# A change to a kernel

A Trainium2 kernel in raw Bass. Each change is traced through the code before it is run; then its result is given, and at the end why.

## The inputs

From the reference program:

~~~python
D_MODEL = 1024
BATCH = 1
SEQ = 1024
DEPTH = 1
CHUNK = 64
D_MIX = D_MODEL
M_HEADS = 4
M_WIDTH = D_MIX // 2
M_HEAD_DIM = M_WIDTH // M_HEADS
CONV_K = 4
A_HEADS = 4
A_WIDTH = D_MIX - M_WIDTH
A_VDIM = A_WIDTH // A_HEADS
A_QKDIM = A_VDIM // 2
D_IN = 4 * M_WIDTH + 2 * M_HEADS + 3 * A_WIDTH
N_BUCKETS = 32
MAX_DISTANCE = 128
Q_BLOCK = 128
N_EXPERTS = 32
TOP_K = 4
D_FF = D_MODEL
SWIGLU_LIMIT = 7.0
SWIGLU_ALPHA = 1.702
EXPERT_BLOCK = 128
EPS = 1e-5
kernel_name = "hybrid_mlstm_diffattn_moe_block"
_drawn_inputs = setup_inputs
def setup_inputs(seed: int = 0) -> dict:
    key = jax.random.key(seed)
    ks = jax.random.split(key, 24)
    f32 = jnp.float32
    nrm = lambda k, s, sc: jax.random.normal(k, s, f32) * sc
    gate_b = jnp.concatenate([
        nrm(ks[5], (DEPTH, M_HEADS), 0.1),
        3.0 + 3.0 * jax.random.uniform(ks[6], (DEPTH, M_HEADS), f32)], axis=-1)
    return {
        "x": jax.random.normal(ks[0], (BATCH, SEQ, D_MODEL), f32),
        "rel_bias": nrm(ks[1], (N_BUCKETS, A_HEADS), 0.5),
        "norm1_g": 1.0 + nrm(ks[2], (DEPTH, D_MODEL), 0.02),
        "w_in": nrm(ks[3], (DEPTH, D_MODEL, D_IN), D_MODEL ** -0.5),
        "conv_w": nrm(ks[4], (DEPTH, CONV_K, 2 * M_WIDTH), CONV_K ** -0.5),
        "conv_b": nrm(ks[7], (DEPTH, 2 * M_WIDTH), 0.01),
        "gate_b": gate_b,
        "mlstm_norm_g": 1.0 + nrm(ks[8], (DEPTH, M_WIDTH), 0.02),
        "lam_q1": nrm(ks[9], (DEPTH, A_QKDIM), 0.1),
        "lam_k1": nrm(ks[10], (DEPTH, A_QKDIM), 0.1),
        "lam_q2": nrm(ks[11], (DEPTH, A_QKDIM), 0.1),
        "lam_k2": nrm(ks[12], (DEPTH, A_QKDIM), 0.1),
        "diff_norm_g": 1.0 + nrm(ks[13], (DEPTH, A_VDIM), 0.02),
        "w_out": nrm(ks[14], (DEPTH, D_MIX, D_MODEL), D_MIX ** -0.5),
        "norm2_g": 1.0 + nrm(ks[15], (DEPTH, D_MODEL), 0.02),
        "router_w": nrm(ks[16], (DEPTH, D_MODEL, N_EXPERTS), D_MODEL ** -0.5),
        "router_b": nrm(ks[17], (DEPTH, N_EXPERTS), 0.01),
        "w_gu": nrm(ks[18], (DEPTH, N_EXPERTS, D_MODEL, 2 * D_FF), D_MODEL ** -0.5),
        "b_gu": nrm(ks[19], (DEPTH, N_EXPERTS, 2 * D_FF), 0.01),
        "w_down": nrm(ks[20], (DEPTH, N_EXPERTS, D_FF, D_MODEL), D_FF ** -0.5),
        "b_down": nrm(ks[21], (DEPTH, N_EXPERTS, D_MODEL), 0.01),
        "final_g": 1.0 + nrm(ks[22], (D_MODEL,), 0.02),
    }
def setup_inputs(seed=0):
    import zlib
    import numpy as np
    out = dict(_drawn_inputs(seed))
    spreads = {}
    factors = {'conv_b': 3.311, 'lam_k1': 4.294, 'b_gu': 8.0, 'b_down': 8.0, 'final_g': 2.824}
    for name, (base, spread) in spreads.items():
        noise = np.random.default_rng([zlib.crc32(name.encode()), seed]).standard_normal(out[name].shape)
        drawn = base * np.exp(spread * noise) if base else spread * noise
        out[name] = __import__('jax').numpy.asarray(drawn.astype(out[name].dtype))
    for name, factor in factors.items():
        out[name] = (out[name] * factor).astype(out[name].dtype)
    return out
~~~

## The kernel

This version passes the check below. Parts that the changes do not touch are left out, as marked.

~~~python
from contextlib import ExitStack
import numpy as np
import concourse.bass as bass
from concourse import mybir
F32 = mybir.dt.float32
F32R = mybir.dt.float32r
I32 = mybir.dt.int32
U32 = mybir.dt.uint32
ACT = mybir.ActivationFunctionType
ALU = mybir.AluOpType
X = mybir.AxisListType.X
P = 128
SEQ = 1024
D_MODEL = 1024
NT = SEQ // P
# ... lines 16 to 18 left out
QKD = 64
CONV_K = 4
N_BUCKETS = 32
MAX_DISTANCE = 128
CHUNK = 64
N_REL = 3 * P - 1
# ... lines 25 to 28 left out
N_EXPERTS = 32
# ... lines 30 to 33 left out
ds = bass.ds
class Steps:
    def __init__(self, sem, per=1, credit=0):
        self.sem, self.per, self.credit = sem, per, credit
    def at(self, turn, k):
        return turn * self.per + (self.credit + k)
# ... lines 40 to 59 left out
def constants():
    f = np.float32
    p = np.arange(P)
    tables = {
# ... lines 64 to 73 left out
        "route_consts": {
            "before": (p[:, None] < p[None, :]).astype(f),
            "upto": (p[:, None] <= p[None, :]).astype(f),
            "unused": np.broadcast_to(np.stack([np.arange(2 * P) + SEQ, np.zeros(2 * P)], axis=1).reshape(1, -1).astype(f), (P, 4 * P)),
            "expert": np.broadcast_to(np.arange(N_EXPERTS, dtype=f), (P, N_EXPERTS)),
            "region": np.broadcast_to(np.arange(N_EXPERTS, dtype=f) * SEQ, (P, N_EXPERTS)),
            "index": np.broadcast_to(np.arange(64, dtype=f), (P, 64)),
            "pick": (p[:, None] % N_EXPERTS == np.arange(N_EXPERTS)[None, :]).astype(f),
# ... lines 82 to 84 left out
    arrays, at = {}, {}
    for table, c in tables.items():
        at[table], n = {}, 0
        for name, v in c.items():
            at[table][name] = (n, n + v.shape[1])
            n += v.shape[1]
        arrays[table] = np.ascontiguousarray(np.concatenate([v.astype(f) for v in c.values()], axis=1))
# ... lines 92 to 117 left out
def norm_and_project(nc, k):
    S = k.steps
# ... lines 120 to 140 left out
    low = S("u_low")
# ... lines 142 to 156 left out
    with ExitStack() as c:
# ... lines 158 to 160 left out
        table = sb("table", [N_BUCKETS, HEADS])
        tabs = sb("tabs", [N_BUCKETS, HEADS, P])
        rows = k.raw_store[2][:, 0:HEADS * N_REL].rearrange("p (h n) -> p h n", n=N_REL)
# ... lines 164 to 177 left out
        uf = [k.raw_store[0][:, p * SEQ:(p + 1) * SEQ].rearrange("p (a b) -> p a b", b=P) for p in range(2)]
        ff, t2, cumf, mm = [xt[0:HEADS, n, :] for n in range(4)]
        packed = k.raw_store[2][:, 0:SEQ]
# ... lines 181 to 195 left out
        def _(sp):
# ... lines 197 to 211 left out
            sp.dma_start(table[:, :], k.d["rel_bias"]).then_inc(tables_loaded, 16)
# ... lines 213 to 221 left out
            sp.dma_start(k.bias_rows.rearrange("h p n -> p h n"), rows[:, :, :]).then_inc(rows_stored, 16)
# ... lines 223 to 243 left out
        def _(pe):
# ... lines 245 to 250 left out
            def product(j):
                g, t, p = ORDER[j]
                past(pe, low, t + 1)
# ... lines 254 to 301 left out
        def _(act):
# ... lines 303 to 310 left out
            def split(t):
                past(act, weighted, t + 1)
                nc.scalar.activation(k.u_high[:, :, t * P:(t + 1) * P], uf[t % 2], ACT.Copy).then_inc(high.sem, 1)
            def split_weights(g, p, q):
# ... lines 315 to 318 left out
                nc.scalar.activation(wh[p][:, at, 0:n], raw[p][:, at, 0:n], ACT.Copy).then_inc(w_high.sem, 1)
            def copy(j):
# ... lines 321 to 323 left out
                if g == 0 and p == 0:
                    past(act, pads, 1)
                    nc.scalar.activation(gp[:, t, :, 0:HEADS], a[:, HALF:HALF + GATES].rearrange("p (a b) -> p a b", b=HEADS), ACT.Copy)
                nc.scalar.activation(k.tok[:, t, g, 2 * p:2 * p + 2, 0:HD], a[:, 0:HALF].rearrange("p (h d) -> p h d", d=HD),
                                     ACT.Copy).then_inc(copied.sem, 1)
# ... lines 329 to 365 left out
            nc.scalar.activation(li, gacc[32:32 + HEADS, :], ACT.Copy).then_inc(g_act.sem, 1)
# ... lines 367 to 379 left out
            nc.scalar.activation(k.wc_h0[:, :, :], k.wc_raw[:, :, :], ACT.Copy).then_inc(k.wc_high.sem, 1)
# ... lines 381 to 383 left out
            nc.scalar.activation(k.a_col[:, :, :], gt[:, :, 0:HEADS], ACT.Copy)
# ... lines 385 to 394 left out
        def _(dve):
# ... lines 396 to 402 left out
            def weight(t):
                past(dve, x_turned, t + 1)
                past(dve, low, t - 1)
                dve.tensor_tensor(uf[t % 2], turned[t % 2][:, :, :], k.g1[:, :, None].broadcast_to([P, KT, P]),
                                  ALU.mult).then_inc(weighted.sem, 1)
            def split(t):
                past(dve, high, t + 1)
                at = slice(t * P, (t + 1) * P)
                dve.tensor_tensor(k.u_low[:, :, at], uf[t % 2], k.u_high[:, :, at], ALU.subtract).then_inc(low.sem, 1)
# ... lines 412 to 415 left out
            def bias_row(h):
                past(dve, row_made, h + 1)
                dve.tensor_copy(rows[:, h, :], pr[:, 0:N_REL]).then_inc(rows_out.sem, 1)
# ... lines 419 to 434 left out
            dve.tensor_copy(tabs[:, :, :], table[:, :, None].broadcast_to([N_BUCKETS, HEADS, P])).then_inc(setup_chain, 1)
# ... lines 436 to 454 left out
            dve.tensor_copy(k.far[:, :], rows[:, :, 0]).then_inc(setup_chain, 1)
# ... lines 456 to 487 left out
            dve.tensor_tensor(pk(32), mprev[:, :, None].broadcast_to([HEADS, NT, P]), mt, ALU.subtract).then_inc(g_dve.sem, 1)
            past(dve, g_dve, step.next())
            dve.tensor_tensor(pk(64), row(t1), mt[:, :, P - 1:P].broadcast_to([HEADS, NT, P]), ALU.subtract).then_inc(g_dve.sem, 1)
# ... lines 491 to 512 left out
def past(eng, steps, n):
    if n > 0:
        eng.wait_ge(steps.sem, n)
# ... lines 516 to 522 left out
    at, n = {}, 0
# ... lines 524 to 531 left out
def heads(nc, k):
    S = k.steps
# ... lines 534 to 568 left out
    with ExitStack() as c:
        sb = lambda n, s, d=F32: c.enter_context(nc.sbuf_tensor(n, s, d))
        two = range(2)
# ... lines 572 to 575 left out
        cx = r2[:, 0:CONV_K - 1 + SEQ]
        qT = [r0[:, 0:SEQ], sb("qT1", [P, SEQ])]
        kT = [r0[:, SEQ:2 * SEQ], sb("kT1", [P, SEQ])]
        ak = [r1[:, 0:SEQ], sb("ak1", [P, SEQ])]
        aq = sb("aq", [P, SEQ])
# ... lines 581 to 584 left out
        oall = [r2[:, SEQ + 4:SEQ + 4 + NT * VW].rearrange("p (t d) -> p t d", d=VW), sb("oall1", [P, NT, VW])]
# ... lines 586 to 588 left out
        pm = [sb(f"pm{m}", [P, SEQ]) for m in two]
# ... lines 590 to 597 left out
        big = c.enter_context(nc.psum_tensor("big", [P, 2, SEQ], F32))
# ... lines 599 to 656 left out
        def _(pe):
# ... lines 658 to 670 left out
            def scores(g):
# ... lines 672 to 676 left out
                for a in range(0, n, 512):
                    cols = slice(a, min(a + 512, n))
                    for m in two:
                        rows = slice(m * QKD, (m + 1) * QKD)
                        last = pe.matmul(big[:, m, cols], aq[rows, at], ak[h % 2][rows, cols], start=True, stop=True)
# ... lines 682 to 753 left out
        def _(act):
            def high(n):
                past(act, w_loaded, 16 * (n + 1))
                past(act, unit_made, 8 * (n // 4) + free_at(n))
                nc.scalar.activation(wh[buffer_of(n // 4, n % 4)][:, :, :], raw[:, :, :], ACT.Copy).then_inc(w_high.sem, 1)
            def out(u):
# ... lines 760 to 770 left out
                nc.scalar.activation(dst, unit_bank(u)[:, :], ACT.Copy).then_inc(unit_out.sem, 1)
# ... lines 772 to 781 left out
            def keys(g):
# ... lines 783 to 786 left out
                nc.scalar.activation(kw[:, :], k_ps, ACT.Copy, scale=k.wk_col[:, t, h:h + 1]).then_inc(kw_ready.sem, 1)
            def copy_quad(g, a, b):
# ... lines 789 to 791 left out
                nc.scalar.activation(pdT[:, a:b, :].rearrange("p n q -> p (n q)"),
                                     turn_ps[:, 0:(b - a) * P], ACT.Copy).then_inc(turned_out.sem, 1)
# ... lines 794 to 802 left out
            def out_num(g):
                h, t = divmod(g, NT)
                past(act, niu, g + 1)
                nc.scalar.activation(oall[h % 2][:, t, 0:HD + 1], n_ps, ACT.Copy).then_inc(n_out.sem, 1)
            def out_values(g):
# ... lines 808 to 813 left out
                nc.scalar.activation(aall[:, t, :], pv_ps, ACT.Copy, scale=r).then_inc(pv_out.sem, 1)
# ... lines 815 to 819 left out
            def copy_mix(h, j, half):
                past(act, turned, turn_at["mix", h, j, half] + 1)
                past(act, mix_stored[half], 16 * (2 * h + 1 - j))
                nc.scalar.activation(mixT[:, half, :], turn_ps[:, :], ACT.Copy,
# ... lines 824 to 875 left out
        def _(dve):
            step = Chain()
            def low(n):
                p = buffer_of(n // 4, n % 4)
                past(dve, w_high, n + 1)
                past(dve, unit_made, 8 * (n // 4) + free_at(n))
                dve.tensor_tensor(wl[p][:, :, :], raw[:, :, :], wh[p][:, :, :], ALU.subtract).then_inc(w_low.sem, 1)
            def conv(h, j, taps):
                w = lambda n: k.conv_w[:, j * HEADS + h, n:n + 1]
                y = (qT, kT)[j][h % 2]
                for n in taps:
                    if n == 0:
                        past(dve, unit_out, 8 * h + (2, 5)[j])
                        ins = dve.tensor_scalar(y[:, :], cx[:, 0:SEQ], w(0), None, ALU.mult)
                    else:
                        ins = dve.scalar_tensor_tensor(out=y[:, :], in0=cx[:, n:n + SEQ], scalar=w(n), in1=y[:, :],
# ... lines 892 to 910 left out
            def maxima(g):
# ... lines 912 to 916 left out
                dve.tensor_tensor(b, b, k.near[:, h, None, 2 * P - near:].broadcast_to([P, 2, near]), ALU.add).then_inc(chain, 1)
# ... lines 918 to 921 left out
            def states(g):
# ... lines 923 to 925 left out
                if t == 0:
                    dve.tensor_copy(cst[:, 0:HD + 1], u_ps).then_inc(state.sem, 1)
                    dve.sem_inc(o_ready.sem, 1)
# ... lines 929 to 969 left out
            def tail_scale(h, j):
                if j:
# ... lines 972 to 976 left out
                    dve.tensor_tensor(a, a, hrs[:, 1, :, None].broadcast_to([P, NT, HD]), ALU.mult).then_inc(mixed.sem, 1)
                    dve.tensor_tensor(den[:, :, 0], den[:, :, 0], hrs[:, 0, :], ALU.mult).then_inc(chain, 1)
                    dve.wait_ge(chain, step.next())
                else:
                    o = oall[h % 2][:, :, 0:HD]
                    dve.tensor_tensor(o, o, den[:, :, :].broadcast_to([P, NT, HD]), ALU.mult).then_inc(mixed.sem, 1)
# ... lines 983 to 989 left out
            def early(h, t):
# ... lines 991 to 993 left out
                elif n < TILES:
                    low(n)
# ... lines 996 to 1004 left out
            def late(h, t):
# ... lines 1006 to 1008 left out
                if t == 0 and h > 0 and n < TILES:
                    low(n)
# ... lines 1011 to 1014 left out
            low(1)
            arg_e(0, 0)
            low(2)
            conv(0, 0, range(CONV_K))
            low(3)
            conv(0, 1, range(CONV_K))
            low(4)
# ... lines 1022 to 1034 left out
class Kit:
    def __init__(self, nc, ctx, d, const_at):
        self.nc, self.ctx, self.d, self.const_at = nc, ctx, d, const_at
        self.passed = self.sem("waits_passed")
    def sb(self, name, shape, dt=F32):
        return self.ctx.enter_context(self.nc.sbuf_tensor(name, shape, dt))
    def name_consts(self, table, tile):
        for name, (a, b) in self.const_at[table].items():
# ... lines 1043 to 1045 left out
    def steps(self, name, per=1, credit=0):
        return Steps(self.sem(name), per, credit)
def front(nc, k):
    k.mix_dram = nc.dram_tensor("mix_dram", (2 * HEADS, P, SEQ), F32, kind="Internal").ap()
    k.m_dram = nc.dram_tensor("m_dram", (HEADS, SEQ), F32, kind="Internal").ap()
    setup(nc, k)
    with ExitStack() as c:
        sb = lambda n, s, d=F32: c.enter_context(nc.sbuf_tensor(n, s, d))
        k.u_high = sb("u_high", [P, KT, SEQ], F32R)
        k.u_low = sb("u_low", [P, KT, SEQ], F32R)
# ... lines 1056 to 1063 left out
        k.wc_raw = r1[:, SEQ:2 * SEQ].rearrange("p (a b) -> p a b", b=P)
        k.wo_loaded = k.steps("wo_prefetched", 16)
        k.wo_raw = [r[:, half * SEQ:half * SEQ + D_MODEL] for r in k.raw_store for half in range(2)]
        k.wc_h0 = sb("wc_h0", [P, KT, P], F32R)
        k.wc_l0 = sb("wc_l0", [P, KT, P], F32R)
        k.wc_loaded, k.wc_high, k.wc_low = k.steps("wc_loaded", 16), k.steps("wc_high"), k.steps("wc_low")
# ... lines 1070 to 1072 left out
HALF_ROWS = P // 2
SPARE = 2 * P
MOST = SEQ // P
CH = 12
# ... lines 1077 to 1083 left out
def mix_and_route(nc, k):
    S = k.steps
# ... lines 1086 to 1113 left out
    earlier = S("earlier", 2)
# ... lines 1115 to 1121 left out
    items = k.sem("items_chain")
# ... lines 1123 to 1125 left out
    with ExitStack() as c:
# ... lines 1127 to 1129 left out
        b_raw = [k.raw[4 + n // 2][0:2 * N_EXPERTS, 2 * (n % 2):2 * (n % 2) + 2, :].rearrange("p a b -> p (a b)") for n in range(3)]
        b_hi = k.raw[5][0:2 * N_EXPERTS, 2:4, :].rearrange("p a b -> p (a b)").bitcast(F32R)
# ... lines 1132 to 1134 left out
        rw = sb("rw", [P, KT, N_EXPERTS])
        rb = sb("rb", [P, N_EXPERTS])
        blank = sb("blank", [P, 4 * P], I32)
        two = range(2)
# ... lines 1139 to 1146 left out
        lg = sb("lg", [P, N_EXPERTS])
        t8 = sb("t8", [P, 8])
        i8 = sb("i8", [P, 8], U32)
# ... lines 1150 to 1153 left out
        oh = sb("oh", [P, TOP_K, N_EXPERTS])
        ohb = sb("ohb", [P, TOP_K, N_EXPERTS])
        mask = sb("mask", [P, N_EXPERTS])
        macc = sb("macc", [P, N_EXPERTS])
        base = sb("base", [P, 1, N_EXPERTS])
# ... lines 1159 to 1162 left out
        it = sb("it", [N_EXPERTS, 16])
        iv = sb("iv", [N_EXPERTS, 3 * ITEMS + 1])
        iw = sb("iw", [N_EXPERTS, 3 * ITEMS])
# ... lines 1166 to 1170 left out
        E = N_EXPERTS
# ... lines 1172 to 1181 left out
        def _(sp):
            for p in range(2):
                sp.sem_inc(stored[p].sem, stored[p].credit)
            def load_mix(i, p):
                sp.dma_start(mx[p][:, :, :], k.mix_dram[:, :, ds((2 * i + p) * P, P)].rearrange("k p n -> p k n")
                             ).then_inc(loaded[p].sem, 16)
            def load_x(i, p):
                sp.dma_start(ht[p][:, :], x_tiles[ds(2 * i + p, 1)].rearrange("o p d -> (o p) d")).then_inc(x_loaded[p].sem, 16)
# ... lines 1190 to 1199 left out
            for q in range(2):
                for n in range(3):
                    sp.dma_start(b_raw[n][q * N_EXPERTS:(q + 1) * N_EXPERTS, :],
                                 k.d["b_experts"].rearrange("e g n -> e (g n)")[:, n * 1024:(n + 1) * 1024]).then_inc(b_loaded.sem, 16)
            sp.wait_ge(blanks.sem, blanks.at(0, 2))
            sp.dma_start(k.slot_table[0:N_EXPERTS * SEQ].rearrange("(p n) o -> p (n o)", p=P), blank[:, :]).then_inc(blank_stored.sem, 16)
            sp.dma_start(k.slot_table[N_EXPERTS * SEQ:].rearrange("(p n) o -> p (n o)", p=16), blank[0:16, 0:8]).then_inc(blank_stored.sem, 16)
            for n in range(SPARE // P):
                for rows in (k.h_dram, k.u2_dram):
                    sp.dma_start(rows[SEQ + n * P:SEQ + (n + 1) * P, :], zrow[:, :]).then_inc(rows_stored.sem, 16)
            def pair(i):
                for p in two:
# ... lines 1212 to 1215 left out
                    at = ds((2 * i + p) * P, P)
# ... lines 1217 to 1233 left out
        def _(act):
            act.sem_inc(m_high.sem, m_high.credit)
            act.sem_inc(u_copied.sem, u_copied.credit)
            def high(i, p):
                act.wait_ge(gated.sem, gated.at(i, p + 1))
                act.wait_ge(o_made.sem, o_made.at(i, p - 1))
                nc.scalar.activation(mh[p][:, :, :], mx[p][:, :, :], ACT.Copy).then_inc(m_high.sem, 1)
# ... lines 1241 to 1250 left out
            def pair(i):
                for p in two:
# ... lines 1253 to 1258 left out
                    nc.scalar.activation(uT[:, :, :], t_ps[:, :, :], ACT.Copy).then_inc(u_copied.sem, 1)
# ... lines 1260 to 1265 left out
            for n in range(KT):
                if n == len(k.wo_raw):
                    past(act, w_loaded, 16 * (KT - n))
                nc.scalar.activation(wh[:, n, :], raw(n), ACT.Copy).then_inc(w_high.sem, 1)
# ... lines 1270 to 1273 left out
        def _(pe):
            pe.sem_inc(logits.sem, logits.credit)
            pe.sem_inc(o_made.sem, o_made.credit)
            pe.sem_inc(u_turned.sem, u_turned.credit)
# ... lines 1278 to 1329 left out
        def _(dve):
            dve.sem_inc(top.sem, top.credit)
            dve.sem_inc(rstd_ready.sem, rstd_ready.credit)
            step = Chain(PER)
            dve.sem_inc(m_low.sem, m_low.credit)
            dve.sem_inc(h_ready.sem, h_ready.credit)
# ... lines 1336 to 1341 left out
            def open_gates(i, p):
                dve.wait_ge(loaded[p].sem, loaded[p].at(i, 16))
                at = ds((2 * i + p) * P, P)
                dve.tensor_tensor(mx[p][:, 0:HEADS, :], mx[p][:, 0:HEADS, :], k.o_gate[:, :, at],
                                  ALU.mult).then_inc(gated.sem, 1)
            def low(i, p):
                dve.wait_ge(m_high.sem, m_high.at(i, p + 1))
                dve.tensor_tensor(ml[p][:, :, :], mx[p][:, :, :], mh[p][:, :, :], ALU.subtract).then_inc(m_low.sem, 1)
            def slots(i, p, b):
# ... lines 1351 to 1354 left out
                dve.tensor_tensor(ohb[:, :, :], oh[:, :, :], base[:, :, :].broadcast_to([P, TOP_K, E]), ALU.mult).then_inc(chain, 1)
# ... lines 1356 to 1370 left out
            def pair(i):
                step.turn(i)
                for p in two:
# ... lines 1374 to 1377 left out
                    if not is_last(i):
                        low(i + 1, p)
# ... lines 1380 to 1384 left out
                    dve.sem_inc(k.passed, 1)
# ... lines 1386 to 1410 left out
                dve.sem_inc(chain, step.left())
            open_gates(0, 0)
            low(0, 0)
# ... lines 1414 to 1417 left out
            low(0, 1)
# ... lines 1419 to 1458 left out
            dve.tensor_scalar(it[:, 5:6], k.c["self"][0:E, :], float(SEQ), None, ALU.mult).then_inc(items, 1)
# ... lines 1460 to 1477 left out
        def _(pool):
            pool.sem_inc(pairs_sent.sem, pairs_sent.credit)
            pool.memset(k.bias[2 * N_EXPERTS:, :].bitcast(F32), 0.0)
            pool.wait_ge(b_loaded.sem, b_loaded.at(0, 96))
            hi, lo = slice(0, N_EXPERTS), slice(N_EXPERTS, 2 * N_EXPERTS)
# ... lines 1483 to 1488 left out
                pool.tensor_tensor(k.bias[lo, n * 1024:(n + 1) * 1024], b_raw[n][lo, :], b_hi[lo, :],
                                   ALU.subtract).then_inc(b_parts.sem, 1)
            pool.wait_ge(b_parts.sem, b_parts.at(0, 3))
            pool.wait_ge(blank_stored.sem, blank_stored.at(0, 32))
            with pool.Fori(0, NT // 2) as i:
                for p in two:
                    pool.wait_ge(slot_ready.sem, slot_ready.at(i, p + 1))
                    pool.sem_inc(k.passed, 1)
                    for n in range(TOP_K):
                        pool.indirect_dma_start(
                            out=k.slot_table, out_offset=bass.IndirectOffsetOnAxis(ap=si[p][:, n:n + 1].bitcast(U32), axis=0),
                            in_=pair_of[p][:, n, :], in_offset=None).then_inc(scattered[p].sem, 16)
                    pool.wait_ge(scattered[p].sem, scattered[p].at(i, 64))
                    pool.sem_inc(pairs_sent.sem, 1)
            first_rows(nc, k, pool, m_low, stored, rows_stored)
ITEM_STEPS = 19
# ... lines 1505 to 1524 stand in the diff
    raw_loaded = k.raw_loaded
    h_split = S("w_high_split", CH)
    l_split = S("w_low_split", CH - len(POOL_CHUNKS), credit=5)
    l_split_pool = S("w_low_split_pool", len(POOL_CHUNKS), credit=2)
    parts_used = S("parts_used", CH, credit=1)
    idx_loaded, xg_loaded = k.idx_loaded, k.xg_loaded
    pairs_kept = S("next_pairs_kept", 1, credit=2)
    x_turned = S("xg_turned", 2, credit=1)
    x_high = S("xg_high", 2, credit=1)
    x_low = S("xg_low", 2, credit=1)
    sel_ready = S("expert_picked", 1)
    gu_read = S("gate_up_read", 4)
    folded = S("second_high_copied", 6)
    y_read = S("y_read", 2, credit=2)
    gate_ready = S("gate_clamped", 4)
    sig_ready = S("sigmoid_ready", 4)
    up_ready = S("second_up_clamped", 4)
    act_ready = S("act_ready", 4, credit=1)
    act_turned = S("act_turned", 4, credit=2)
    a_high = S("act_high", 4)
# ... lines 1545 to 1551 stand in the diff
        bias, raw = k.bias, k.raw
        wh = [sb(f"wh{s}", [P, 4, 512], F32R) for s in range(HIGHS)]
        wl = [sb(f"wl{s}", [P, 4, 512], F32R) for s in range(LOWS)]
        table = k.pairs
        ahead = sb("pairs_next", [P, 2, 2], I32)
        mine = sb("pairs_mine", [P, 2, 2], I32)
        xg = k.xg
        xh, xl = sb("xh", [P, KT, P], F32R), sb("xl", [P, KT, P], F32R)
        ah, al = sb("ah", [P, KT, P], F32R), sb("al", [P, KT, P], F32R)
        xb = sb("xb", [P, KT, P], F32R)
        ab = sb("ab", [P, KT, P], F32R)
        sel = sb("sel", [P, 2, P], F32R)
        tg = sb("tg", [P, 2, 256])
        uc = sb("uc", [P, 2, 256])
        hh = sb("hh", [H, 512])
        av = [sb(f"av{s}", [P, 2, 256]) for s in range(2)]
        y = sb("y", [P, 2, D_MODEL])
# ... lines 1569 to 1572 left out
        count = lambda eng: eng.value_load(k.items[0:1, 3 * ITEMS:3 * ITEMS + 1], min_val=1, max_val=ITEMS - 2)
        gate = lambda rows, b: mine[rows, b, 1:2].bitcast(F32)
        def low_done(i, ch):
            turns, own = divmod(ch, CH)
            on_pool = own in POOL_CHUNKS
            steps = l_split_pool if on_pool else l_split
            before = sum((c in POOL_CHUNKS) == on_pool for c in range(own + 1))
            return steps.sem, steps.at(i, turns * steps.per + before)
        @block.sync
        def _(sp):
            def chunk(i, e, ch):
                sp.wait_ge(*low_done(i, ch - RAW))
                sp.dma_start(raw[ch % RAW][:, :, :], k.d["w_experts"][ds(e, 1), ch % CH].rearrange("o p k n -> (o p) k n")
                             ).then_inc(raw_loaded[ch % RAW].sem, 16)
            items = count(sp)
            with sp.Fori(0, items) as i:
                e = sp.value_load(k.items[0:1, ds(i, 1)], min_val=0, max_val=N_EXPERTS - 1)
                for ch in range(RAW, CH):
                    chunk(i, e, ch)
                e = sp.value_load(k.items[0:1, ds(i + 1, 1)], min_val=0, max_val=N_EXPERTS - 1)
                for ch in range(CH, CH + RAW):
                    chunk(i, e, ch)
            for s in range(RAW):
                sp.wait_ge(raw_loaded[s].sem, raw_loaded[s].at(items, 16))
            sp.sem_inc(k.passed, 1)
# ... lines 1598 to 1609 stand in the diff
            pool.tensor_tensor(wl[ch % LOWS][:, :, :], raw[ch % RAW][:, :, :], wh[ch % HIGHS][:, :, :],
                               ALU.subtract).then_inc(l_split_pool.sem, 1)
        @block.gpsimd
        def _(pool):
# ... lines 1614 to 1647 stand in the diff
                def add(b, rows, n):
                    pool.indirect_dma_start(
                        out=k.h_dram, out_offset=bass.IndirectOffsetOnAxis(ap=mine[rows, b, 0:1].bitcast(U32), axis=0),
                        in_=y[rows, b, :], in_offset=None, compute_op=ALU.add).then_inc(y_stored.sem, n)
                with pool.If(both > 0):
                    add(0, slice(0, P), 16)
                    add(1, slice(0, H), 16)
                with pool.Else():
# ... lines 1656 to 1664 stand in the diff
                both = eng.value_load(k.items[0:1, ds(i + 2 * ITEMS, 1)], min_val=0, max_val=1)
                with eng.If(both > 0):
                    body(i, 2)
                with eng.Else():
                    body(i, 1)
        @block.tensor
        def _(pe):
            pe.sem_inc(parts_used.sem, parts_used.credit)
            def turn(b):
                for n in range(KT):
                    last = pe.transpose(x_ps[:, n, :], xg[b][:, n * P:(n + 1) * P], k.c["ident"])
                last.then_inc(x_turned.sem, 1)
            def turn_next(i):
                pe.wait_ge(xg_loaded.sem, xg_loaded.at(i, 64))
                turn(0)
            def turn_act(i, g, blocks):
                pe.wait_ge(act_ready.sem, act_ready.at(i, g + 1))
# ... lines 1682 to 1686 left out
            def biases(i, g, blocks):
# ... lines 1688 to 1691 left out
                for b in range(blocks):
                    pe.matmul(acc[g % 2][b][:, :], sel[:, b, :], bias[:, g * 512:(g + 1) * 512], start=True, stop=False)
# ... lines 1694 to 1707 left out
            def second_block(ch):
# ... lines 1709 to 1712 left out
                for kk in range(4):
                    n = half * 4 + kk
                    pe.matmul(out[0:H, :], both[:, n, H:], w_lo[:, kk, :], start=False, stop=False)
                    last = pe.matmul(out[:, :], both[:, n, :], w_hi[:, kk, :], start=False, stop=half == 1 and kk == 3)
                return last
            def products(i, ch, blocks):
# ... lines 1719 to 1723 left out
                last.then_inc(parts_used.sem, 1)
            def item(i, blocks):
# ... lines 1726 to 1728 left out
                else:
                    pe.sem_inc(x_turned.sem, 1)
                pe.wait_ge(sel_ready.sem, sel_ready.at(i, 1))
                if blocks == 2:
# ... lines 1733 to 1736 left out
                    for ch in range(2):
                        second_block(ch).then_inc(parts_used.sem, 1)
# ... lines 1739 to 1741 left out
                        turn_act(i, (ch - 3) // 2, blocks)
                pe.wait_ge(a_low.sem, a_low.at(i, 2))
                products(i, 8, blocks)
                turn_next(i)
                products(i, 9, blocks)
                turn_act(i, 3, blocks)
                products(i, 10, blocks)
                products(i, 11, blocks)
            pe.sem_inc(act_turned.sem, act_turned.credit)
            pe.wait_ge(pairs_kept.sem, pairs_kept.at(0, 0))
            pe.wait_ge(xg_loaded.sem, xg_loaded.at(0, 32))
            turn(0)
            per_item(pe, item)
        @block.scalar
        def _(act):
            def high(i, ch):
                act.wait_ge(raw_loaded[ch % RAW].sem, raw_loaded[ch % RAW].at(i, 16 * (ch // RAW + 1)))
# ... lines 1759 to 1764 stand in the diff
                return nc.scalar.activation(xb[:, :, H:], x_ps[:, :, 0:H], ACT.Copy)
            def high_next(i):
                act.wait_ge(x_turned.sem, x_turned.at(i, 2))
                copy_x(0).then_inc(x_high.sem, 1)
            def high_second(i):
                act.wait_ge(x_turned.sem, x_turned.at(i, 1))
                copy_x(1).then_inc(x_high.sem, 1)
            def fold_high(i, g):
                act.wait_ge(parts_used.sem, parts_used.at(i, LAST_CHUNK[g] + 1))
                if g == 0:
                    act.wait_ge(y_read.sem, y_read.at(i, 0))
                else:
                    act.wait_ge(gate_ready.sem, gate_ready.at(i, g))
                    act.wait_ge(up_ready.sem, up_ready.at(i, g))
                nc.scalar.activation(hh[:, :], acc[g % 2][1][H:, :], ACT.Copy).then_inc(folded.sem, 1)
            def silu(i, g, blocks):
                act.wait_ge(gate_ready.sem, gate_ready.at(i, g + 1))
                nc.scalar.activation(tg[:, 0:blocks, :], tg[:, 0:blocks, :], ACT.Silu,
                                     scale=ALPHA).then_inc(sig_ready.sem, 1)
            def high_act(i, g, blocks):
                act.wait_ge(act_turned.sem, act_turned.at(i, g + 1))
                if g == 0:
                    act.wait_ge(parts_used.sem, parts_used.at(i, 0))
                last = nc.scalar.activation(ah[:, 2 * g:2 * g + 2, :], a_ps[:, 0, :, :], ACT.Copy, scale=1.0 / ALPHA)
                if blocks == 2:
                    last = nc.scalar.activation(ab[:, 2 * g:2 * g + 2, H:], a_ps[:, 1, :, 0:H], ACT.Copy,
                                                scale=1.0 / ALPHA)
                last.then_inc(a_high.sem, 1)
# ... lines 1793 to 1799 stand in the diff
                    first.then_inc(y_read.sem, 1)
                else:
                    if half == 0:
                        act.wait_ge(gate_ready.sem, gate_ready.at(i, 4))
                        act.wait_ge(up_ready.sem, up_ready.at(i, 4))
                    else:
                        act.wait_ge(y_read.sem, y_read.at(i, 1))
                    nc.scalar.activation(hh[:, :], acc[half][1][H:, :], ACT.Copy,
                                         scale=gate(slice(H, P), 1)).then_inc(folded.sem, 1)
            def item(i, blocks):
                if blocks == 2:
                    high_second(i)
                high(i, HIGHS - 1)
                for g in range(4):
                    high(i, 2 * g + HIGHS)
                    if blocks == 2:
                        fold_high(i, g)
                    silu(i, g, blocks)
                    if g == 0 and blocks == 1:
                        act.sem_inc(x_high.sem, 1)
                    high(i, 2 * g + HIGHS + 1)
                    if g < 3:
# ... lines 1822 to 1827 stand in the diff
                high(i, CH + 4)
                out(i, 1, blocks)
                if blocks == 1:
# ... lines 1831 to 1836 stand in the diff
            copy_x(0).then_inc(x_high.sem, 1)
            for ch in range(1, HIGHS - 1):
                high(0, ch)
            per_item(act, item)
        @block.vector
        def _(dve):
            dve.sem_inc(act_ready.sem, act_ready.credit)
            dve.sem_inc(a_low.sem, a_low.credit)
            dve.memset(xg[1][H:, :], 0.0).then_inc(pairs_kept.sem, 1)
            dve.memset(tg[H:, 1, :], 0.0)
            dve.memset(uc[H:, 1, :], 0.0)
            def low(i, ch):
                if ch % CH in POOL_CHUNKS:
                    return
                dve.wait_ge(h_split.sem, h_split.at(i, ch + 1))
                if ch >= LOWS - 1:
                    dve.wait_ge(parts_used.sem, parts_used.at(i, ch - LOWS + 1))
                dve.tensor_tensor(wl[ch % LOWS][:, :, :], raw[ch % RAW][:, :, :], wh[ch % HIGHS][:, :, :],
                                  ALU.subtract).then_inc(l_split.sem, 1)
            def rest_x(b):
                if b == 0:
                    return dve.tensor_tensor(xl[:, :, :], x_ps[:, :, :], xh[:, :, :], ALU.subtract)
                return dve.tensor_tensor(xb[:, :, 0:H], x_ps[:, :, 0:H], xb[:, :, H:], ALU.subtract)
# ... lines 1860 to 1864 left out
                rest_x(1).then_inc(x_low.sem, 1)
            def swiglu(i, g, blocks):
                dve.wait_ge(parts_used.sem, parts_used.at(i, LAST_CHUNK[g] + 1))
                first, second = acc[g % 2]
                gate_1 = dve.tensor_scalar(tg[:, 0, :], first[:, 0:256], LIMIT, None, ALU.min)
                if blocks == 1:
                    gate_1.then_inc(gate_ready.sem, 1)
                up_1 = dve.tensor_scalar(uc[:, 0, :], first[:, 256:512], LIMIT, -LIMIT, ALU.min, ALU.max)
                if blocks == 1:
                    up_1.then_inc(gu_read.sem, 1)
                    dve.sem_inc(up_ready.sem, 1)
                else:
                    dve.wait_ge(folded.sem, folded.at(i, g + 1))
                    dve.tensor_tensor(hh[:, :], second[0:H, :], hh[:, :], ALU.add).then_inc(gu_read.sem, 1)
                    dve.wait_ge(gu_read.sem, gu_read.at(i, g + 1))
                    dve.tensor_scalar(tg[0:H, 1, :], hh[:, 0:256], LIMIT, None, ALU.min).then_inc(gate_ready.sem, 1)
# ... lines 1881 to 1886 stand in the diff
                                         in1=tg[:, 0:blocks, :], op0=ALU.add, op1=ALU.mult).then_inc(act_ready.sem, 1)
            def low_act(i, g, blocks):
                dve.wait_ge(a_high.sem, a_high.at(i, g + 1))
                at = slice(2 * g, 2 * g + 2)
                last = dve.scalar_tensor_tensor(out=al[:, at, :], in0=a_ps[:, 0, :, :], scalar=1.0 / ALPHA,
                                                in1=ah[:, at, :], op0=ALU.mult, op1=ALU.subtract)
                if blocks == 2:
                    last = dve.scalar_tensor_tensor(out=ab[:, at, 0:H], in0=a_ps[:, 1, :, 0:H], scalar=1.0 / ALPHA,
                                                    in1=ab[:, at, H:], op0=ALU.mult, op1=ALU.subtract)
                last.then_inc(a_low.sem, 1)
            def out_second(i, half):
                dve.wait_ge(folded.sem, folded.at(i, 5 + half))
                dve.scalar_tensor_tensor(out=y[0:H, 1, half * 512:half * 512 + 512], in0=acc[half][1][0:H, :],
                                         scalar=gate(slice(0, H), 1), in1=hh[:, :],
                                         op0=ALU.mult, op1=ALU.add).then_inc(y_read.sem, 1)
            def item(i, blocks):
                if blocks == 2:
# ... lines 1904 to 1910 stand in the diff
                    low(i, 2 * g + 5)
                    if g < 3:
                        low_act(i, g, blocks)
                low_next(i)
                low_act(i, 3, blocks)
                low(i, CH)
                low(i, CH + 1)
                if blocks == 2:
                    out_second(i, 0)
                low(i, CH + 2)
                if blocks == 2:
                    out_second(i, 1)
            dve.sem_inc(l_split.sem, l_split.credit)
            low(0, 0)
            dve.wait_ge(x_high.sem, x_high.at(0, 0))
            rest_x(0).then_inc(x_low.sem, 1)
            for ch in range(1, LOWS - 1):
                low(0, ch)
            per_item(dve, item)
def final_norm(nc, k, out):
    S = k.steps
# ... lines 1932 to 1970 left out
                dve.reciprocal(rstd[:, at], rms[:, at]).then_inc(rstd_ready.sem, 1)
                dve.wait_ge(rstd_ready.sem, rstd_ready.at(1, g + 1))
                for t in (2 * g, 2 * g + 1):
                    dve.scalar_tensor_tensor(out=ot[:, t, :], in0=ht[:, t, :], scalar=rstd[:, t:t + 1], in1=fg[:, :],
                                             op0=ALU.mult, op1=ALU.mult).then_inc(normed.sem, 1)
def back(nc, k, out):
    k.h_dram = nc.dram_tensor("h_dram", (SEQ + SPARE, D_MODEL), F32, kind="Internal").ap()
    k.u2_dram = nc.dram_tensor("u2_dram", (SEQ + SPARE, D_MODEL), F32, kind="Internal").ap()
    k.slot_table = nc.dram_tensor("slot_table", (N_EXPERTS * SEQ + HALF_ROWS, 2), I32, kind="Internal").ap()
    k.items = k.sb("items", [1, 3 * ITEMS + 1], I32)
    with ExitStack() as c:
        k.route_cons = c.enter_context(nc.sbuf_tensor("route_cons", [P, k.d["route_consts"].shape[1]], F32))
        k.name_consts("route_consts", k.route_cons)
        k.raw = [r[:, 0:4 * 512].rearrange("p (a b) -> p a b", b=512) for r in k.raw_store]
        k.raw += [c.enter_context(nc.sbuf_tensor(f"raw{s}", [P, 4, 512], F32)) for s in range(len(k.raw), RAW)]
        k.bias = c.enter_context(nc.sbuf_tensor("bias", [P, 6 * 512], F32R))
# ... lines 1987 to 1993 stand in the diff
        k.o_gate_scope.close()
        experts(nc, k)
    final_norm(nc, k, out)
def lay_out(inputs):
    x = {n: np.asarray(a) for n, a in inputs.items()}
    ca = np.ascontiguousarray
    mw = HEADS * HD
    w_in = x["w_in"][0]
    c0, c1 = 4 * mw, 4 * mw + 2 * HEADS
    feature_tiles = lambda w: w.reshape(KT, P, -1).transpose(1, 0, 2)
    starts = [0, mw, c1, c1 + mw]
    chan = np.stack([feature_tiles(w_in[:, s + h * HD:s + (h + 1) * HD]) for h in range(HEADS) for s in starts]
                    + [feature_tiles(w_in[:, 3 * mw + h * HD:3 * mw + (h + 1) * HD]) for h in range(HEADS)])
    tok = [w_in[:, s + n:s + n + mw // 2] for s in (2 * mw, c1 + 2 * mw) for n in (0, mw // 2)]
    tok_gates = feature_tiles(np.concatenate([tok[0], w_in[:, c0 + HEADS:c1], w_in[:, c0:c0 + HEADS]], axis=1))
    tok = np.stack([feature_tiles(w) for w in tok[1:]])
    consts, _ = constants()
    half = lambda w: w.reshape(N_EXPERTS, 2, KT // 2, P, -1).transpose(1, 0, 3, 2, 4)
    gu, dn = x["w_gu"][0], x["w_down"][0]
    groups = [np.concatenate([gu[:, :, g * 256:(g + 1) * 256], gu[:, :, D_FF + g * 256:D_FF + (g + 1) * 256]], axis=2)
# ... lines 2014 to 2016 left out
    experts = np.stack([halves[g][s] for g, s in order], axis=1)
    bg, bd = x["b_gu"][0], x["b_down"][0]
    biases = np.stack([np.concatenate([bg[:, g * 256:(g + 1) * 256], bg[:, D_FF + g * 256:D_FF + (g + 1) * 256]], axis=1)
                       for g in range(4)] + [bd[:, g * 512:(g + 1) * 512] for g in range(2)], axis=1)
# ... lines 2021 to 2034 left out
def build(nc, d, out):
    with ExitStack() as ctx:
        k = Kit(nc, ctx, d, constants()[1])
        k.raw_store = [ctx.enter_context(nc.sbuf_tensor(f"raw{s}", [P, w], F32, side="right"))
                       for s, w in enumerate((4 * 512, 4 * 512, 4 * 512 + 32))]
        k.o_gate_scope = ctx.enter_context(ExitStack())
        k.o_gate = k.o_gate_scope.enter_context(nc.sbuf_tensor("o_gate", [P, HEADS, SEQ], F32, side="right"))
        front(nc, k)
        back(nc, k, out)
def kernel(**inputs):
# ... lines 2045 to 2051 left out
    out = nc.dram_tensor("out_0", (SEQ, D_MODEL), F32, kind="ExternalOutput")
    build(nc, d, out.ap())
    r = _run(nc, [arrays], core_ids=[0])
    return r.results[0]["out_0"].reshape(1, SEQ, D_MODEL)
~~~

## The check

Each version is built for the chip and then run in the instruction-level simulator with its race detector on. The run must end, and the outputs must be finite and agree with the reference within bounds. A version can fail by a data race, a semaphore race, a deadlock, NaN or inf, wrong values, a read of memory that it has not written, or a refusal by the build. The simulator fills memory that was never written with NaN and refuses most reads of bytes that still belong to an earlier tile.

## Change 1, to the kernel above

~~~diff
--- before.py
+++ after.py
@@ -1505,20 +1505,20 @@
 def first_rows(nc, k, pool, m_low, stored, rows_stored):
     H = HALF_ROWS
     pool.dma_start(k.pairs[:, 0, :], k.slot_table[0:P, :]).then_inc(k.idx_loaded.sem, 16)
-    for q in range(2):
-        pool.dma_start(k.pairs[q * H:(q + 1) * H, 1, :], k.slot_table[P:P + H, :]).then_inc(k.idx_loaded.sem, 16)
+    pool.dma_start(k.pairs[0:H, 1, :], k.slot_table[P:P + H, :]).then_inc(k.idx_loaded.sem, 16)
     for p in range(2):
         pool.wait_ge(stored[p].sem, stored[p].at(NT // 2, 0))
     pool.wait_ge(rows_stored.sem, rows_stored.at(4, 0))
     pool.wait_ge(m_low.sem, m_low.at(NT // 2, 0))
-    pool.wait_ge(k.idx_loaded.sem, k.idx_loaded.at(0, 48))
+    pool.wait_ge(k.idx_loaded.sem, k.idx_loaded.at(0, 32))
     pool.sem_inc(k.passed, 1)
     gather_rows(k, pool)
 def gather_rows(k, pool):
     for b, rows in ((0, slice(0, P)), (1, slice(0, HALF_ROWS))):
         pool.indirect_dma_start(
             out=k.xg[b][rows, :], out_offset=None, in_=k.u2_dram,
-            in_offset=bass.IndirectOffsetOnAxis(ap=k.pairs[rows, b, 0:1].bitcast(U32), axis=0)).then_inc(k.xg_loaded.sem, 16)
+            in_offset=bass.IndirectOffsetOnAxis(ap=k.pairs[rows, b, 0:1].bitcast(U32), axis=0),
+            bounds_check=SEQ - 1, oob_is_err=False).then_inc(k.xg_loaded.sem, 16)
 def experts(nc, k):
     S = k.steps
     H = HALF_ROWS
@@ -1545,7 +1545,7 @@
     a_low = S("act_low", 4, credit=1)
     y_stored = S("y_stored", 32)
     rows_added = S("rows_added", 1)
-    mine_ready = S("mine_ready", 1)
+    mine_ready = S("mine_ready", 2)
     with ExitStack() as c:
         sb = lambda n, s, d=F32: c.enter_context(nc.sbuf_tensor(n, s, d))
         ps = lambda n, s: c.enter_context(nc.psum_tensor(n, s, F32))
@@ -1598,12 +1598,7 @@
         def fetch(pool, n):
             slot = pool.value_load(k.items[0:1, ds(n + ITEMS, 1)], min_val=0, max_val=N_EXPERTS * SEQ - P)
             pool.dma_start(table[:, 0, :], k.slot_table[ds(slot, P), :]).then_inc(idx_loaded.sem, 16)
-            for q in range(2):
-                pool.dma_start(table[q * H:(q + 1) * H, 1, :], k.slot_table[ds(slot + P, H), :]).then_inc(idx_loaded.sem, 16)
-        def pick(pool, n):
-            e = pool.value_load(k.items[0:1, ds(n, 1)], min_val=0, max_val=N_EXPERTS - 1)
-            pool.tensor_copy(sel[:, 0, :], k.c["pick"][:, ds(e, 1)].broadcast_to([P, P]))
-            pool.tensor_copy(sel[:, 1, 0:H], k.c["pick"][:, ds(e, 1)].broadcast_to([P, H])).then_inc(sel_ready.sem, 1)
+            pool.dma_start(table[0:H, 1, :], k.slot_table[ds(slot + P, H), :]).then_inc(idx_loaded.sem, 16)
         def pool_low(pool, i, ch):
             pool.wait_ge(h_split.sem, h_split.at(i, ch + 1))
             pool.wait_ge(parts_used.sem, parts_used.at(i, ch - LOWS + 1))
@@ -1614,34 +1609,37 @@
             pool.sem_inc(l_split_pool.sem, l_split_pool.credit)
             pool.dma_start(mine[:, 0, :], k.slot_table[0:P, :]).then_inc(y_stored.sem, 32)
             pool.memset(sel[:, 1, H:].bitcast(F32), 0.0).then_inc(pairs_kept.sem, 1)
-            pick(pool, 0)
             pool.wait_ge(pairs_kept.sem, pairs_kept.at(0, 0))
             pool.wait_ge(xg_loaded.sem, xg_loaded.at(0, 32))
-            pool.tensor_copy(ahead[:, :, :], table[:, :, :]).then_inc(pairs_kept.sem, 1)
+            pool.tensor_copy(ahead[:, 0, :], table[:, 0, :])
+            pool.tensor_copy(ahead[0:H, 1, :], table[0:H, 1, :]).then_inc(pairs_kept.sem, 1)
             pool.wait_ge(pairs_kept.sem, pairs_kept.at(0, 1))
             pool.sem_inc(k.passed, 1)
             fetch(pool, 1)
             with pool.Fori(0, count(pool)) as i:
                 pool.wait_ge(x_turned.sem, x_turned.at(i, 1))
-                pool.wait_ge(idx_loaded.sem, idx_loaded.at(i, 96))
+                pool.wait_ge(idx_loaded.sem, idx_loaded.at(i, 64))
                 pool.sem_inc(k.passed, 1)
                 gather_rows(k, pool)
                 pool.wait_ge(y_stored.sem, y_stored.at(i, 32))
                 pool.sem_inc(rows_added.sem, 1)
                 pool.wait_ge(pairs_kept.sem, pairs_kept.at(i, 1))
                 pool.sem_inc(k.passed, 1)
-                pool.tensor_copy(mine[:, :, :], ahead[:, :, :]).then_inc(mine_ready.sem, 1)
+                pool.tensor_copy(mine[:, 0, :], ahead[:, 0, :])
+                pool.tensor_copy(mine[0:H, 1, :], ahead[0:H, 1, :]).then_inc(mine_ready.sem, 1)
                 pool.wait_ge(mine_ready.sem, mine_ready.at(i, 1))
+                pool.sem_inc(k.passed, 1)
+                pool.tensor_copy(mine[H:, 1, :], ahead[0:H, 1, :]).then_inc(mine_ready.sem, 1)
+                pool.wait_ge(mine_ready.sem, mine_ready.at(i, 2))
                 pool.wait_ge(xg_loaded.sem, xg_loaded.at(i, 64))
                 pool.sem_inc(k.passed, 1)
-                pool.tensor_copy(ahead[:, :, :], table[:, :, :]).then_inc(pairs_kept.sem, 1)
+                pool.tensor_copy(ahead[:, 0, :], table[:, 0, :])
+                pool.tensor_copy(ahead[0:H, 1, :], table[0:H, 1, :]).then_inc(pairs_kept.sem, 1)
                 pool.wait_ge(pairs_kept.sem, pairs_kept.at(i, 2))
                 pool.sem_inc(k.passed, 1)
                 fetch(pool, i + 2)
                 pool.wait_ge(act_ready.sem, act_ready.at(i, 4))
                 pool_low(pool, i, 11)
-                pool.wait_ge(parts_used.sem, parts_used.at(i, 10))
-                pick(pool, i + 1)
                 both = pool.value_load(k.items[0:1, ds(i + 2 * ITEMS, 1)], min_val=0, max_val=1)
                 pool.wait_ge(y_read.sem, y_read.at(i, 2))
                 pool.sem_inc(k.passed, 1)
@@ -1656,9 +1654,8 @@
                     add(0, slice(0, P), 32)
             items = count(pool)
             pool.wait_ge(xg_loaded.sem, xg_loaded.at(items, 32))
-            pool.wait_ge(idx_loaded.sem, idx_loaded.at(items, 96))
+            pool.wait_ge(idx_loaded.sem, idx_loaded.at(items, 64))
             pool.wait_ge(y_stored.sem, y_stored.at(items, 32))
-            pool.wait_ge(sel_ready.sem, sel_ready.at(items, 1))
             pool.sem_inc(k.passed, 1)
         def per_item(eng, body):
             with eng.Fori(0, count(eng)) as i:
@@ -1759,6 +1756,10 @@
                 if ch >= HIGHS - 1:
                     act.wait_ge(parts_used.sem, parts_used.at(i, ch - HIGHS + 1))
                 nc.scalar.activation(wh[ch % HIGHS][:, :, :], raw[ch % RAW][:, :, :], ACT.Copy).then_inc(h_split.sem, 1)
+            def pick(n):
+                e = act.value_load(k.items[0:1, ds(n, 1)], min_val=0, max_val=N_EXPERTS - 1)
+                nc.scalar.activation(sel[:, :, :].rearrange("p a b -> p (a b)")[:, 0:P + H],
+                                     k.c["pick"][:, ds(e, 1)].broadcast_to([P, P + H]), ACT.Copy).then_inc(sel_ready.sem, 1)
             def copy_x(b):
                 if b == 0:
                     return nc.scalar.activation(xh[:, :, :], x_ps[:, :, :], ACT.Copy)
@@ -1793,7 +1794,7 @@
             def out(i, half, blocks):
                 act.wait_ge(parts_used.sem, parts_used.at(i, LAST_CHUNK[4 + half] + 1))
                 act.wait_ge(rows_added.sem, rows_added.at(i, 1))
-                act.wait_ge(mine_ready.sem, mine_ready.at(i, 1))
+                act.wait_ge(mine_ready.sem, mine_ready.at(i, 2))
                 first = nc.scalar.activation(y[:, 0, half * 512:half * 512 + 512], acc[half][0][:, :], ACT.Copy,
                                              scale=gate(slice(0, P), 0))
                 if blocks == 1:
@@ -1822,6 +1823,8 @@
                         high_act(i, g, blocks)
                 high_next(i)
                 high_act(i, 3, blocks)
+                act.wait_ge(parts_used.sem, parts_used.at(i, 10))
+                pick(i + 1)
                 high(i, CH + 2)
                 high(i, CH + 3)
                 out(i, 0, blocks)
@@ -1831,6 +1834,7 @@
                     act.wait_ge(y_read.sem, y_read.at(i, 2))
                     act.sem_inc(folded.sem, folded.per)
             nc.scalar.preload_act_table(ACT.Silu)
+            pick(0)
             act.sem_inc(y_read.sem, y_read.credit)
             high(0, 0)
             act.wait_ge(x_turned.sem, x_turned.at(0, 0))
@@ -1881,6 +1885,8 @@
                     dve.tensor_scalar(uc[0:H, 1, :], hh[:, 256:512], LIMIT, -LIMIT, ALU.min, ALU.max).then_inc(up_ready.sem, 1)
                     dve.wait_ge(up_ready.sem, up_ready.at(i, g + 1))
                 dve.wait_ge(gu_read.sem, gu_read.at(i, g + 1))
+                if g == 3:
+                    low(i, 2 * g + 4)
                 dve.wait_ge(sig_ready.sem, sig_ready.at(i, g + 1))
                 dve.wait_ge(act_turned.sem, act_turned.at(i, g - 1))
                 dve.scalar_tensor_tensor(out=av[g % 2][:, 0:blocks, :], in0=uc[:, 0:blocks, :], scalar=1.0,
@@ -1904,7 +1910,8 @@
                     low_second(i)
                 low(i, 3)
                 for g in range(4):
-                    low(i, 2 * g + 4)
+                    if g < 3:
+                        low(i, 2 * g + 4)
                     swiglu(i, g, blocks)
                     if g == 0 and blocks == 1:
                         dve.sem_inc(x_low.sem, 1)
@@ -1987,7 +1994,7 @@
         k.mx = [c.enter_context(nc.sbuf_tensor(f"mx{p}", [P, KT, P], F32)) for p in range(2)]
         k.xg = [m[:, :, :].rearrange("p a b -> p (a b)") for m in k.mx]
         k.pairs = c.enter_context(nc.sbuf_tensor("pairs", [P, 2, 2], I32))
-        k.idx_loaded = k.steps("idx_loaded", 48)
+        k.idx_loaded = k.steps("idx_loaded", 32)
         k.xg_loaded = k.steps("xg_loaded", 32)
         k.raw_loaded = [k.steps(f"raw_loaded{s}", 16 * CH // RAW) for s in range(RAW)]
         mix_and_route(nc, k)
~~~

### Trace

1. Hunks in order.
- `first_rows` and `fetch`: one DMA into `k.pairs[0:H, 1, :]` replaces two; the `idx_loaded` wait goes from 48 to 32.
- `gather_rows`: adds `bounds_check=SEQ - 1, oob_is_err=False`; touches `k.xg`, which aliases `k.mx`.
- `mine_ready` per turn goes from 1 to 2.
- `pick` leaves the pool, with the pool's `parts_used.at(i, 10)` wait and its final `sel_ready` wait.
- Pool copies `table` to `ahead` and `ahead` to `mine` are split by block; a new copy writes `mine[H:, 1, :]` from `ahead[0:H, 1, :]`; `idx_loaded` waits go from 96 to 64.
- ACT gains `pick`, writing `sel` columns 0 to 191; `out` waits on `mine_ready.at(i, 2)`.
- DVE moves `low(i, 10)` into `swiglu` for g = 3.
- `idx_loaded` per turn goes from 48 to 32.

2. `idx_loaded`. Each fill is two DMAs, 32 in all. `first_rows` waits for 32. The prologue's `fetch(pool, 1)` brings 64. Trip 0 waits 0·32+64 = 64 and trip 3 waits 160, which is the first fill plus fetches 1 to 4. Fetch i+2 is issued later in trip i, after that wait, so each wait equals the full issued count. At the end 32·(items+2) has been issued, and `at(items, 64)` = 32·items+64 agrees.

3. Unwritten halves. `table[H:, 1, :]` and `ahead[H:, 1, :]` now have no writer. Does anything read them? The gather for b = 1 reads `k.pairs[0:64, 1, 0:1]`, and every new copy reads `[:, 0, :]` or `[0:H, 1, :]`. `gate(slice(H, P), 1)` reads `mine[64:128, 1, 1:2]`, which the new copy writes on every trip. Both halves held the same slot rows before, so the values are unchanged.

4. `mine_ready`. Trip i increments twice, and the pool waits 2i+1, then 2i+2. ACT's `out` waits 2i+2 before reading either gate. The copy of `mine[:, 0, :]` carries no increment, but the block 1 copy after it does. The Trainium skill ("GPSIMD Engine Reference") states that a Pool instruction completes when all eight cores are done and that each core starts its share of N+1 after finishing its share of N, while warning that consecutive instructions are no barrier between cores. The cross-partition copy reads `ahead[0:H, 1, :]`, written in the previous trip and covered by `pool.wait_ge(pairs_kept.sem, pairs_kept.at(i, 1))`. The overwrite of `ahead` follows the wait for 2i+2. Against earlier readers of `mine`, the scatter is covered by `y_stored.at(i, 32)`, and that scatter itself followed `y_read.at(i-1, 2)`. Whether a Pool copy from partitions 0–63 to 64–127 is accepted cannot be settled: the Trainium skill does not say. This stays an open risk.

5. `pick` on ACT. The output is [128, 192] F32R: block 0 in columns 0–127 and block 1 columns 0–63 in 128–191. The pool's memset of `sel[:, 1, H:]` covers 192–255, which is disjoint. ACT already writes F32R tiles, for example `wh`, and both operands are in SBUF. The increments stay one per item plus one, and PE waits `sel_ready.at(i, 1)` = i+1. For the overwrite, `parts_used` has per 12 and credit 1, so `at(i, 10)` = 12i+11, meaning chunks 0 to 9 are done. The calls of `biases` are left out; the wait value is the one the pool used. Can ACT's new wait block for ever? Chunk 9 follows `turn_next(i)` on PE, but `high_act(i, 3)` stands just before it on ACT and waits on `act_turned.at(i, 4)`. PE issues `turn_act(i, 3)` after `products(i, 9)`, so chunk 9 is already in flight and needs nothing further from ACT. The removed final `sel_ready` wait guarded only the last pick, which now sits in ACT's own stream ahead of waited increments.

6. Pool waits removed with `pick`. After `pool_low(pool, i, 11)` the pool still waits `y_read.at(i, 2)` before the scatter, which lies after chunk 11, so dropping `parts_used.at(i, 10)` frees nothing.

7. `low(i, 10)` moved. The order of `l_split` increments is unchanged: `low(9)`, `low(10)`, `low(11)`. `swiglu(i, 3)` first waits for `LAST_CHUNK[3]`, a gate/up chunk among 0 to 7, which needs no chunk 10 low part. PE needs it at `products(i, 10)`, after `turn_act(i, 3)` and so after `act_ready`, which follows the moved call. ACT's `high(i, 2g+HIGHS)` may wait for a raw buffer that SP refills after `low_done(i, ch - RAW)`. `RAW` and `HIGHS` are left out. A cycle needs a `high` before `fold_high(i, 3)` to depend on chunk 10, that is 6+HIGHS−RAW ≥ 10; `k.raw[5]` shows RAW ≥ 6, so HIGHS would need to be 10 or more. The call `high(i, CH + 4)` as the last of an item points to HIGHS near 6, and the cycle does not form.

8. The bounds check. Which indices reach the gather? `unused` holds rows `np.arange(2 * P) + SEQ` with gate 0, and `blank` fills the whole slot table before the real pairs are scattered; the copy into `blank` is left out. Unused slots therefore carry indices 1024 to 1279. In the passing code these gather the spare rows of `u2_dram`, stored from `zrow`. With the bound at 1023 those rows are out of bounds, not an error, and read as skipped, so the row of `xg` keeps its old bytes. There are 4096 pairs over 32 experts, about 128 each against 192 slots per item, so many rows are skipped.

9. What do skipped rows hold? `xg[b]` is `k.mx[b]` rearranged. `load_mix` writes `mx[p][:, :, :]` whole under that same tensor, and `open_gates` scales it by finite gates. The first gather waits on `m_low.at(NT // 2, 0)`. `xg[1][H:, :]` is zeroed by the DVE memset. So skipped rows are written, finite data: mix values or an earlier token's row. A token row becomes a column after the transpose and an output partition after the matmul, so it touches no other token. The clamps at `LIMIT` bound the activation, and `out` multiplies by gate 0, giving 0. The scatter-add is unchanged and sends those rows to `h_dram` rows 1024 and above. What the simulator does with skipped rows and with the completion count is not stated in the Trainium skill beyond all 16 engines posting their increment on the software path. If it left NaN there, a failure would follow.

10. Weighing. The semaphore counts agree on every trip, the dropped halves have no reader, and no wait cycle forms. No certain fault was found. The riskiest new access is PE's transpose of skipped `xg` rows, closed by `k.xg = [m[:, :, :].rearrange(...) for m in k.mx]` together with the full write in `load_mix`. Possible faults remain, in order: a refusal of the partition-shifting Pool copy or of the ACT pick, a race flagged on the copies without their own increment, and NaN from skipped rows. The version is expected to pass.

Verdict before the run: it passes the check (chance of passing: 62 in 100).

### Result

The version passed the check. It also gave the right result on a Trainium2 chip.

## Why change 1 passed

A near version failed with a data race:

~~~text
RaceCondition: Serialization hazard (Pool instruction with Q7 core 0 writing SBUF partitions 64-79 then Pool instruction with Q7 core 4 writing SBUF partitions 64-79): the earlier instruction is Pool instruction #84 and engine Pool is only synchronized with Pool instructions through #79 when the current instruction issues; two Q7 cores both reading, or both writing, the same 16 SBUF partitions at the same time can corrupt data and hang the Pool engine (seen on trn2 hardware). Make the Pool engine wait for the earlier instruction's completion before it issues the current one.
Earlier instruction:
[cut]
~~~

From that version to this one:

~~~diff
--- before.py
+++ after.py
@@ -1546,5 +1546,5 @@
     y_stored = S("y_stored", 32)
     rows_added = S("rows_added", 1)
-    mine_ready = S("mine_ready", 1)
+    mine_ready = S("mine_ready", 2)
     with ExitStack() as c:
         sb = lambda n, s, d=F32: c.enter_context(nc.sbuf_tensor(n, s, d))
@@ -1626,8 +1626,10 @@
                 pool.wait_ge(pairs_kept.sem, pairs_kept.at(i, 1))
                 pool.sem_inc(k.passed, 1)
-                pool.tensor_copy(mine[H:, 1, :], ahead[0:H, 1, :])
                 pool.tensor_copy(mine[:, 0, :], ahead[:, 0, :])
                 pool.tensor_copy(mine[0:H, 1, :], ahead[0:H, 1, :]).then_inc(mine_ready.sem, 1)
                 pool.wait_ge(mine_ready.sem, mine_ready.at(i, 1))
+                pool.sem_inc(k.passed, 1)
+                pool.tensor_copy(mine[H:, 1, :], ahead[0:H, 1, :]).then_inc(mine_ready.sem, 1)
+                pool.wait_ge(mine_ready.sem, mine_ready.at(i, 2))
                 pool.wait_ge(xg_loaded.sem, xg_loaded.at(i, 64))
                 pool.sem_inc(k.passed, 1)
@@ -1793,5 +1795,5 @@
                 act.wait_ge(parts_used.sem, parts_used.at(i, LAST_CHUNK[4 + half] + 1))
                 act.wait_ge(rows_added.sem, rows_added.at(i, 1))
-                act.wait_ge(mine_ready.sem, mine_ready.at(i, 1))
+                act.wait_ge(mine_ready.sem, mine_ready.at(i, 2))
                 first = nc.scalar.activation(y[:, 0, half * 512:half * 512 + 512], acc[half][0][:, :], ACT.Copy,
                                              scale=gate(slice(0, P), 0))
~~~

The riskiest line is the partition-shifting copy `pool.tensor_copy(mine[H:, 1, :], ahead[0:H, 1, :])`. The message states the deciding rule: two Q7 cores both reading, or both writing, the same 16 SBUF partitions at once can corrupt data and hang Pool. It names core 0 and then core 4 writing partitions 64-79. In the near version these are the shifting copy, the only printed Pool copy that shifts partitions, and `pool.tensor_copy(mine[:, 0, :], ahead[:, 0, :])` directly behind it, with no wait between them. The Trainium skill ("GPSIMD Engine Reference") says that consecutive Pool instructions are no barrier between cores, but it warns only of reading what another core wrote; the message's rule is wider.

This version fences the copy on both sides. `pool.wait_ge(mine_ready.sem, mine_ready.at(i, 1))`, value 2i+1, holds it until the two aligned copies have finished. `mine_ready.at(i, 2)`, value 2i+2, holds back the following copies into `ahead` on the pool and the gate reads in ACT's `out`. The copies into `mine` of the kernel before the change were partition-aligned, so each core kept to its own partitions. The chip run gave the right result.

The trace in hindsight. The forecast was right. One detail is false: step 7 lists `low(11)` among the `l_split` increments, but `pool_low(pool, i, 11)` makes that part and counts it on `l_split_pool`, while DVE's `low` returns at once for chunks in `POOL_CHUNKS`; the order of the other increments holds. Step 4 counted both `mine_ready` waits and cited the cross-core warning, but it tested the copies only for the order of reads against writes of the same bytes and missed that the 2i+1 wait separates two cores writing partitions 64-79. Step 10 named the skipped `xg` rows as the riskiest access instead. The result settles the open doubts: the shifting copy and ACT's `pick` build, the copies without their own increment raise no race, and skipped rows bring no NaN to the output. Step 5 rested on the left-out calls of `biases`, step 7 on a lower bound for `RAW` and an estimate of `HIGHS`, step 8 on the left-out fill of `blank`.

To carry over. When a change adds a Pool copy whose output partitions differ from its input partitions, check that a wait that covers the earlier instruction's completion, or an explicit drain, stands between it and each other Pool instruction, before or behind it, in which a different Q7 core works on the same 16-partition group, both reading or both writing, even where the bytes are disjoint.
